# A change to a kernel

A Trainium2 kernel in Tile. Each change is traced through the code before it is run; then its result is given, and at the end why.

## The inputs

From the reference program:

~~~python
D_MODEL = 1024
BATCH = 1
SEQ = 256
DEPTH = 2
HEAD_DIM = 64
ROPE_DIM = HEAD_DIM // 4
ROPE_THETA = 500000.0
RMS_EPS = 1e-6
Q_BLOCK = 128
NEG_INF = -1e30
POS_BIG = 1e30
MOBA_HEADS = 6
MOBA_BLOCK = 256
MOBA_TOPK = 3
NSA_HEADS = 4
NSA_CMP_LEN = 32
NSA_CMP_STRIDE = 16
NSA_CMP_HIDDEN = 4 * HEAD_DIM
NSA_SLC_BLOCK = 64
NSA_SLC_TOPN = 16
NSA_WINDOW = 512
FOX_HEADS = 6
N_BRANCH = 3
MOBA_W = MOBA_HEADS * HEAD_DIM
NSA_W = NSA_HEADS * HEAD_DIM
FOX_W = FOX_HEADS * HEAD_DIM
IN_SPLITS = (MOBA_W,) * 4 + (NSA_W,) + (HEAD_DIM,) * 6 + (3 * NSA_HEADS, NSA_W) + (FOX_W,) * 3 + (FOX_HEADS, FOX_W, N_BRANCH * D_MODEL)
IN_COLS = sum(IN_SPLITS)
ATTN_SCALE = HEAD_DIM ** -0.5
kernel_name = "hybrid_moba_nsa_fox_gated"
_drawn_inputs = setup_inputs
def setup_inputs(seed: int = 0) -> dict:
    key = jax.random.key(seed)
    ks = jax.random.split(key, 16)
    f32 = jnp.float32
    def nrm(k, shape, scale):
        return jax.random.normal(k, shape, f32) * scale
    cmp_in = NSA_CMP_LEN * HEAD_DIM
    return {
        'x': nrm(ks[0], (BATCH, SEQ, D_MODEL), 1.0),
        'norm_g': 1.0 + nrm(ks[1], (DEPTH, D_MODEL), 0.02),
        'w_in': nrm(ks[2], (DEPTH, D_MODEL, IN_COLS), D_MODEL ** -0.5),
        'b_f': 3.0 + nrm(ks[3], (DEPTH, FOX_HEADS), 0.5),
        'b_gate': nrm(ks[4], (DEPTH, N_BRANCH * D_MODEL), 0.01),
        'moba_qk_g': 1.0 + nrm(ks[5], (DEPTH, 2, HEAD_DIM), 0.02),
        'nsa_q_g': 1.0 + nrm(ks[6], (DEPTH, HEAD_DIM), 0.02),
        'nsa_k_g': 1.0 + nrm(ks[7], (DEPTH, 3, HEAD_DIM), 0.02),
        'fox_qk_g': 1.0 + nrm(ks[8], (DEPTH, 2, HEAD_DIM), 0.02),
        'cmp_pe': nrm(ks[9], (DEPTH, 2, NSA_CMP_LEN, HEAD_DIM), 0.1),
        'cmp_w1': nrm(ks[10], (DEPTH, 2, cmp_in, NSA_CMP_HIDDEN), cmp_in ** -0.5),
        'cmp_w2': nrm(ks[11], (DEPTH, 2, NSA_CMP_HIDDEN, HEAD_DIM), NSA_CMP_HIDDEN ** -0.5),
        'w_up_moba': nrm(ks[12], (DEPTH, MOBA_W, D_MODEL), MOBA_W ** -0.5),
        'w_up_nsa': nrm(ks[13], (DEPTH, NSA_W, D_MODEL), NSA_W ** -0.5),
        'w_up_fox': nrm(ks[14], (DEPTH, FOX_W, D_MODEL), FOX_W ** -0.5),
        'w_out': nrm(ks[15], (DEPTH, D_MODEL, D_MODEL), D_MODEL ** -0.5),
    }
def setup_inputs(seed=0):
    import zlib
    import numpy as np
    out = dict(_drawn_inputs(seed))
    spreads = {}
    factors = {'norm_g': 6.865,
     'b_gate': 8.0,
     'moba_qk_g': 8.0,
     'nsa_q_g': 8.0,
     'nsa_k_g': 8.0,
     'fox_qk_g': 8.0,
     'cmp_pe': 4.179}
    for name, (base, spread) in spreads.items():
        noise = np.random.default_rng([zlib.crc32(name.encode()), seed]).standard_normal(out[name].shape)
        drawn = base * np.exp(spread * noise) if base else spread * noise
        out[name] = __import__('jax').numpy.asarray(drawn.astype(out[name].dtype))
    for name, factor in factors.items():
        out[name] = (out[name] * factor).astype(out[name].dtype)
    return out
~~~

## The kernel

This version passes the check below. Parts that the changes do not touch are left out, as marked.

~~~python
from contextlib import ExitStack
import numpy as np
import concourse.bass as bass
import concourse.tile as tile
from concourse import mybir
from concourse._compat import with_exitstack
F32 = mybir.dt.float32
F32R = mybir.dt.float32r
AF = mybir.ActivationFunctionType
ALU = mybir.AluOpType
AX = mybir.AxisListType
PSUM = bass.MemoryType.PSUM
S, D, L, HD = 256, 1024, 2, 64
KD = D // 128
NT = S // 128
EPS = 1e-6
THETA = 500000.0
SCALE = HD ** -0.5
MH, NH, FH = 6, 4, 6
CL, CS, CH = 32, 16, 256
NCMP = (S - CL) // CS + 1
NEG = -1e30
BIG = 3e38
C_MQ, C_MK, C_MV, C_MZ = 0, 384, 768, 1152
C_NQ, C_KW = 1536, 2048
C_FQ, C_FK, C_FV, C_FF = 2444, 2828, 3212, 3596
# ... lines 27 to 33 stand in the diff
    def rope(pos):
        ang = (pos.astype(np.float32)[:, None] * inv[None, :]).astype(np.float32).astype(np.float64)
# ... lines 36 to 42 stand in the diff
    end = np.arange(32) * CS + CL - 1
    ok = (end[None, :] <= t[:, None]) & (np.arange(32) < NCMP)[None, :]
    c, s = rope(t)
    for n in range(NT):
        r = slice(n * 128, n * 128 + 128)
        k[:, K_CMASK + n * 32:K_CMASK + n * 32 + 32] = np.where(ok[r], 0.0, NEG)
        k[:, K_CM01 + n * 32:K_CM01 + n * 32 + 32] = ok[r]
        k[:, K_COS + n * 16:K_COS + n * 16 + 16] = c[r]
        k[:, K_SIN + n * 16:K_SIN + n * 16 + 16] = s[r]
    c, s = rope(end[:NCMP])
    k[:NCMP, K_CROPE:K_CROPE + 16] = c
    k[:NCMP, K_CROPE + 16:K_CROPE + 32] = s
    for kv in range(2):
        for part in range(2):
            for j in range(NCMP):
# ... lines 58 to 70 stand in the diff
    pgs = ctx.enter_context(tc.tile_pool(name="pgs", bufs=18))
    wst = ctx.enter_context(tc.tile_pool(name="wst", bufs=3))
    wsp = ctx.enter_context(tc.tile_pool(name="wsp", bufs=6))
    wk = ctx.enter_context(tc.tile_pool(name="wk", bufs=2))
    sm = ctx.enter_context(tc.tile_pool(name="sm", bufs=2))
# ... lines 76 to 102 stand in the diff
    tri = tabs[:, K_TRI:K_TRI + 128]
# ... lines 104 to 137 stand in the diff
    nosync = mybir.DependencyInfo(mybir.DependencyClass.NoSync, mybir.DependencyReason.DATA)
    def after(i, others):
        for o in others:
            tc.add_manual_dep(i.ins, o.ins.name, nosync, reason="one table set after the other")
    clock = [0.0]
    running, waiting = [], []
    def unit(gen, deps=(), lag=1.5, limit=None):
        u = {"gen": gen, "deps": list(deps), "lag": lag, "limit": limit, "at": 0.0, "done": None}
        waiting.append(u)
        return u
    def advance(u):
        try:
            u["at"] = clock[0] + next(u["gen"])
        except StopIteration:
            u["done"] = clock[0]
            running.remove(u)
    def tick(us):
        clock[0] += us
# ... lines 156 to 165 stand in the diff
            advance(u)
    def finish(*us):
        while any(u["done"] is None for u in us):
            tick(0.25)
    AHEAD = 6
    tiles = []
    used = [0]
    def chunk(blocks, n):
        out_ = []
        for block in blocks:
            kk = max(b for _, b, _ in block)
            st = {"block": block, "n": n, "kk": kk}
            m = 1024 // n
            for k in range(0, kk, m):
                w_ = {"st": st, "k": k, "m": min(m, kk - k), "at": len(tiles)}
                tiles.append(w_)
                out_ += [(w_, i) for i in range(w_["m"])]
        return out_
    def split(w_):
        st = w_["st"]
        n, kk = st["n"], st["kk"]
        if "t" not in st:
            st["t"] = wst.tile([128, 2048], F32, name="st")
            v = st["t"][:, 0:kk * n].rearrange("p (k n) -> p k n", n=n)
            for a, b, src in st["block"]:
                if isinstance(src, tuple):
                    for r, s_ in src:
                        nc.sync.dma_start(v[r, a:b], s_)
                else:
                    nc.sync.dma_start(v[:, a:b], src)
        c = w_["m"] * n
        sv = st["t"][:, w_["k"] * n:w_["k"] * n + c]
        wh = wsp.tile([128, 1024], F32R, name="wh")
        wl = wsp.tile([128, 1024], F32R, name="wl")
# ... lines 200 to 210 stand in the diff
        return w[k0 * 128:k1 * 128, c0:c0 + n].rearrange("(k p) n -> p k n", p=128)
    def cols(w, c0, n):
        return chunk([[(0, 4, rows_of(w, 0, 4, c0, n))], [(0, 4, rows_of(w, 4, 8, c0, n))]], n)
    def mm3(ps, sh, sl, wh, wl, first, last):
        T.matmul(ps, sh, wh, start=first, stop=False)
        T.matmul(ps, sh, wl, start=False, stop=False)
# ... lines 217 to 227 stand in the diff
            mm3(ps[t][:, 0:n], act[t][0][:, k, :], act[t][1][:, k, :], h, lo, first, last)
            if order or t == NT - 1:
                tick(3 * n * 0.00042 * (1 if order else NT))
    def rsqrt(dst, src, mul, shape, pre=()):
        def tile_(nm):
            a = sm.tile([128, 16], F32, name=nm)[0:shape[0]]
            if len(shape) == 3:
                return a.rearrange("p (a b) -> p a b", a=shape[1])[:, :, 0:shape[2]]
            return a[:, 0:shape[1]]
        v, y, a = tile_("rs_v"), tile_("rs_y"), tile_("rs_a")
        V.tensor_scalar(v, src, mul, EPS, op0=ALU.mult, op1=ALU.add)
        after(A.activation(y, v, AF.Ln), pre)
        A.activation(y, y, AF.Exp, scale=-0.5)
        V.scalar_tensor_tensor(a, v, -0.5, y, op0=ALU.mult, op1=ALU.mult)
        V.tensor_tensor(a, a, y, op=ALU.mult)
        V.scalar_tensor_tensor(dst, a, 1.5, y, op0=ALU.add, op1=ALU.mult)
    def new_T():
        return [(pgs.tile([128, KD, 128], F32R, name="hT", tag="page"),
                 pgs.tile([128, KD, 128], F32R, name="lT", tag="page")) for _ in range(NT)]
    def transpose_split(dst, k0, blocks, gains=None):
        n = len(blocks)
        h, lo = dst[0][:, k0:k0 + n, :], dst[1][:, k0:k0 + n, :]
        ps = pat.tile([128, 512], F32, name="at")
        p3 = ps[:, 0:n * 128].rearrange("p (k c) -> p k c", k=n)
        for k in range(n):
            T.transpose(p3[:, k, :], blocks[k], ident)
        if gains is not None:
            f = wk.tile([128, 4, 128], F32, name="tmp", bufs=4)[:, 0:n]
            V.tensor_tensor(f, p3, gains[:, :, None].to_broadcast([128, n, 128]), op=ALU.mult)
            p3 = f
        A.activation(h, p3, AF.Copy)
        V.tensor_tensor(lo, p3, h.bitcast(F32), op=ALU.subtract)
# ... lines 260 to 263 left out
    def layer(l):
        w = w_in[l]
        sh = {}
        exps, sigs = [], []
        def begin():
            sh["pre"] = A.preload_act_table_set("natural_log_exp_and_others")
            after(sh["pre"], state["sigs"])
            sh["om"] = [pgs.tile([128, D], F32, name=f"om{i}", tag="page") for i in range(NT)]
            sh["ssq"] = sm.tile([128, NT], F32, name="ssq")
            sh["hT"] = new_T()
            sh["z"] = [pgs.tile([128, D], F32, name=f"z{t}", tag="page") for t in range(NT)]
        def start(t):
            yield 1.2 if l else 0
            for g in range(2):
                transpose_split(sh["hT"][t], g * 4, blocks_of(xs[t], g * 4, 4),
                                ngc[:, l * KD + g * 4:l * KD + g * 4 + 4])
                yield 0.1
        def start_r():
            for t in range(NT):
                A.activation(sh["om"][t], xs[t], AF.Square, accum_out=sh["ssq"][:, t:t + 1])
            sh["r"] = lay.tile([128, NT], F32, name="rt")
            rsqrt(sh["r"], sh["ssq"], 1.0 / D, (128, NT), [sh["pre"]])
        def rope_tables():
            sh["rtab"] = {}
            for key in ("nq", "ns", "nw", "mq", "mk"):
                g = gbc[:, gain_row(key, l), :]
                rt = lay.tile([128, NT, 2, 16], F32, name="rtab_" + key)
                cv = tabs[:, K_COS:K_COS + 32].rearrange("p (t c) -> p t c", t=NT)
                sv = tabs[:, K_SIN:K_SIN + 32].rearrange("p (t c) -> p t c", t=NT)
# ... lines 293 to 300 left out
        def sumsq(ss, ps, t, col, nh, h0=0):
# ... lines 302 to 319 left out
        def to_cols(q, dst, t, pairs, key):
            ps = pat.tile([128, 512], F32, name="at")
            p3 = ps[:, 0:pairs * 128].rearrange("p (k c) -> p k c", k=pairs)
            qf = q.rearrange("p h d -> p (h d)")
            for k in range(pairs):
                T.transpose(p3[:, k, :], qf[:, k * 128:(k + 1) * 128], ident)
            gr = gain_row(key, l)
            A.activation(dst[:, :, t * 128:(t + 1) * 128], p3, AF.Copy, scale=gcol[:, gr:gr + 1])
        def heads_scaled(ps, rr, col, nh, key):
            res = []
            for t in range(NT):
                q = wk.tile([128, 6, HD], F32, name="qn", bufs=4)[:, 0:nh]
                res.append(q)
# ... lines 333 to 337 left out
        def shared_scaled(ps, col, rr, i, key):
            res = []
            for t in range(NT):
                q = wk.tile([128, 6, HD], F32, name="qn", bufs=4)[:, 0:2]
                res.append(q)
                V.tensor_scalar(q, ps[t][:, col:col + HD][:, None, :].to_broadcast([128, 2, HD]),
                                rr[:, t, i:i + 1], None, op0=ALU.mult)
                rope(q, key, t, 2)
            return res
        def new_ss():
            return sm.tile([128, NT, 8], F32, name="ss")
        def qk_post(key):
            ps = sh["ps_" + key]
            sh["T_" + key] = pgs.tile([128, 3, S], F32, name="qkT", tag="page")
            ss = new_ss()
# ... lines 353 to 359 stand in the diff
        def v_post(key):
            ps = sh["ps_" + key]
            sh[key] = pgs.tile([128, NT, 384], F32, name="v", tag="page")
            for t in range(NT):
                evac(ps, t, 0, 384, sh[key][:, t, :])
            yield 0
        def attend(qT, kTf, vf, h, bank, hb, rsum, bias=False):
            lo = (h % 2) * HD
            wait = in_turn()
            ps = pat.tile([128, 512], F32, name="at")
            p = wk.tile([128, 384], F32, name="p")
            pt = wk.tile([128, 384], F32, name="pt")
            keys = [(t, 128 * (t + 1), ps[:, t * 128:t * 128 + 128 * (t + 1)]) for t in range(NT)]
            for t, nk, sp in keys:
                qs = slice(t * 128, (t + 1) * 128)
                T.matmul(sp, qT[lo:lo + HD, h // 2, qs], kTf(lo)[:, 0:nk], start=True, stop=not bias)
                if bias:
                    r = slice(lo, lo + 38)
                    T.matmul(sp, selr[r, h:h + 1].to_broadcast([38, 128]), cneg[r, 0:nk], start=False, stop=False)
                    T.matmul(sp, cpos[r, qs], selr[r, h:h + 1].to_broadcast([38, nk]), start=False, stop=True)
            for t, nk, sp in keys:
                u = wk.tile([128, 256], F32, name="u")[:, 0:nk]
                nm = sm.tile([128, 1], F32, name="nm", bufs=4)
                V.tensor_tensor_reduce(out=u, in0=sp, in1=tabs[:, K_MASK + 256 - nk:K_MASK + 256],
                                       scale=-SCALE, scalar=BIG, op0=ALU.add, op1=ALU.min, accum_out=nm)
                exps.append(A.activation(p[:, t * 128:t * 128 + nk], u, AF.Exp, bias=nm, scale=-1.0,
                                         accum_out=rsum[:, t, hb:hb + 1]))
            yield LAG_S
            pts = pat.tile([128, 512], F32, name="at")
            for s in range(3):
                T.transpose(pts[:, s * 128:(s + 1) * 128], p[:, s * 128:(s + 1) * 128], ident)
            V.tensor_copy(pt, pts[:, 0:384])
            yield LAG_P
            yield from wait()
            turn[1] += 1
            bank = bank()
            T.matmul(bank[:, 0, hb, :], pt[:, 0:128], vf(0), start=True, stop=True)
            T.matmul(bank[:, 1, hb, :], pt[:, 128:256], vf(0), start=True, stop=False)
            T.matmul(bank[:, 1, hb, :], pt[:, 256:384], vf(1), start=False, stop=True)
# ... lines 399 to 401 left out
        def in_turn():
            me = turn[0]
            turn[0] += 1
            def wait():
                while turn[1] != me:
                    yield 0.2
            return wait
        def group(nh, head, close, deps):
# ... lines 410 to 414 left out
            def run(i):
                if i == 0:
                    g["rsum"] = sm.tile([128, NT, 4], F32, name="rsum")[:, :, 0:nh]
                yield from head(i, bank, g["rsum"])
                if i == nh - 1:
                    close(g["bank"], g["rsum"])
            return [unit(run(i), deps, 1.5, HEADS) for i in range(nh)]
        def heads3(q, k, v, g, zc, bias, deps):
            def head(h3, bank, rsum):
                h = g * 3 + h3
                return attend(sh["T_" + q], lambda lo: sh["T_" + k][lo:lo + HD, h // 2, :],
# ... lines 426 to 432 left out
        def gated(bank, rsum, b, first=False):
            V.reciprocal(rsum, rsum)
            V.tensor_tensor(rsum, rsum, sh["ng"].rearrange("p t (h b) -> p t h b", b=3)[:, :, :, b], op=ALU.mult)
            for t in range(NT):
                o = sh["om"][t][:, 384:640].rearrange("p (h d) -> p h d", d=HD)
                g = rsum[:, t, :, None].to_broadcast([128, NH, HD])
                if first:
# ... lines 440 to 445 left out
        def nsa_heads(b, v, deps):
            def head(h, bank, rsum):
                return attend(sh["nqT"], lambda lo: sh["kT2"][lo:lo + HD, b, :], lambda kt: sh[v][:, kt, :],
                              h, bank, h, rsum)
            return group(4, head, lambda bank, rsum: gated(bank, rsum, b + 1, b == 0), deps)
        def post_a():
            ps = sh["ps_a"]
            sh["nqT"] = lay.tile([128, 2, S], F32, name="nqT")
            sh["kT2"] = lay.tile([128, 2, S], F32, name="kT2")
            sh["kv"] = lay.tile([128, NT, 128], F32, name="kv")
            sh["vsl"] = lay.tile([128, NT, HD], F32, name="vsl")
            ss = new_ss()
            for t in range(NT):
                evac(ps, t, 256, 128, sh["kv"][:, t, :])
                sumsq(ss, ps, t, 0, 4)
                sumsq(ss, ps, t, 384, 1, h0=4)
                evac(ps, t, 448, HD, sh["vsl"][:, t, :])
# ... lines 463 to 469 stand in the diff
            for t in range(NT):
                to_cols(ks[t], sh["kT2"][:, 0:1], t, 1, "ns")
                yield 0.2
        def post_b():
            ps = sh["ps_b"]
            sh["vw"] = lay.tile([128, NT, HD], F32, name="vw")
            sh["ng"] = lay.tile([128, NT, 12], F32, name="ng")
            ss = new_ss()
            for t in range(NT):
                sumsq(ss, ps, t, 0, 1)
                evac(ps, t, 64, HD, sh["vw"][:, t, :])
                evac(ps, t, 128, 12, sh["ng"][:, t, :])
                evac(ps, t, 140, 256, sh["z"][t][:, 384:640])
            ks = shared_scaled(ps, 0, head_factors(ss, 1), 0, "nw")
            ng = sh["ng"]
# ... lines 485 to 497 stand in the diff
            for v in range(2):
                zf = wk.tile([128, 16, 16], F32, name="zf", bufs=1)
                V.tensor_tensor(zf, ps[:, 0:S].rearrange("p (a b) -> p a b", b=16),
                                peT[:, l, v * 16:v * 16 + 16][:, None, :].to_broadcast([128, 16, 16]), op=ALU.add)
                for kv in range(2):
                    r = slice(kv * 64, kv * 64 + 64)
                    zh = Z[v][r, :, 2 * kv, :].rearrange("p o b -> p b o")
                    zl = Z[v][r, :, 2 * kv + 1, :].rearrange("p o b -> p b o")
                    A.activation(zh, zf[r], AF.Copy)
                    V.tensor_tensor(zl, zf[r], zh.bitcast(F32), op=ALU.subtract)
        def cmp_zeros():
            sh["Z"] = [pgs.tile([128, 16, 4, 16], F32R, name=f"Z{v}", tag="page") for v in range(2)]
            for z_ in sh["Z"]:
                for r, k in ((slice(0, 64), 2), (slice(64, 128), 0)):
                    G.tensor_copy(z_[r, :, k:k + 2, :], zer[r][:, :, None, None].to_broadcast([64, 16, 2, 16]))
        def load_w1(i):
            src = tuple((slice(kv * 64, kv * 64 + 64),
                         cmp_w1[l, kv, i * 8 * HD:(i + 1) * 8 * HD, :].rearrange("(i d) n -> d i n", d=HD))
                        for kv in range(2))
            return chunk([[(0, 8, src)]], CH)
        def mm_w1(b, ps):
# ... lines 519 to 521 left out
            for q in range(8):
                i = b * 8 + q
                h, lo = part(ps[q])
                c, j = divmod(i, 16)
                st = sh["Z"][c][:, j].rearrange("p k b -> p (k b)")[:, c:c + 63]
                T.matmul(U, st, h, start=i == 0, stop=False)
                T.matmul(U, st, lo, start=False, stop=i == CL - 1)
                if q % 4 == 3:
                    tick(8 * 0.11)
        def cmp_post():
            Us = wk.tile([64, CH], F32, name="zf", bufs=1)
            A.activation(Us[0:63], sh["U"][0:63, 0:CH], AF.Copy)
            yield 1.0
            ps = pat.tile([128, 512], F32, name="at")
            for c in range(2):
                T.matmul(ps[:, c * 32:c * 32 + 30], Us[0:63, c * 128:(c + 1) * 128],
                         tabs[0:63, K_SEL:K_SEL + 30], start=True, stop=True)
            hid = ps[:, 0:64].rearrange("p (c j) -> p c j", c=2)[:, :, 0:30]
            sg = sm.tile([128, 2, 30], F32, name="sg")
            hs = sm.tile([128, 2, 30], F32, name="hs")
# ... lines 542 to 544 left out
            V.tensor_tensor(hs, hid, sg, op=ALU.mult)
            yield 3.0
            ps = pat.tile([128, 512], F32, name="at")
            for kv in range(2):
                for c in range(2):
                    T.matmul(ps[0:NCMP, kv * HD:(kv + 1) * HD], hs[:, c, kv * NCMP:(kv + 1) * NCMP],
                             w2s[:, l, kv, c, :], start=c == 0, stop=c == 1)
# ... lines 552 to 560 left out
            V.tensor_tensor(kc, kc, ncg[0:NCMP, l, :][:, None, :].to_broadcast([NCMP, 2, HD]), op=ALU.mult)
            ra = sm.tile([16, 2, 16], F32, name="ra")[0:NCMP]
            rb = sm.tile([16, 2, 16], F32, name="rb")[0:NCMP]
            cr = tabs[0:NCMP, K_CROPE:K_CROPE + 32]
# ... lines 565 to 574 left out
            yield 6.0
            ps = pat.tile([128, 512], F32, name="at")
            T.transpose(ps[:, 0:NCMP], kc.rearrange("p a d -> p (a d)"), ident[0:NCMP, 0:NCMP])
# ... lines 578 to 580 left out
        def cmp_heads():
            wait = in_turn()
            wc = lay.tile([128, NT, 4], F32, name="wc")
            ucs, pcs = [], []
            for t in range(NT):
                ps = pat.tile([128, 512], F32, name="at")
                for hp in range(2):
                    T.matmul(ps[:, hp * 64:hp * 64 + 64], sh["nqT"][:, hp, t * 128:(t + 1) * 128],
                             sh["kcb"].rearrange("p a j -> p (a j)"), start=True, stop=True)
                s3 = ps[:, 0:128].rearrange("p (h j) -> p h j", j=32)
                uc = wk.tile([128, 4, 32], F32, name="uc")
                mc = sm.tile([128, 4], F32, name="mc")
                cm = tabs[:, K_CMASK + 32 * t:K_CMASK + 32 * t + 32]
                c1 = tabs[:, K_CM01 + 32 * t:K_CM01 + 32 * t + 32]
                V.tensor_tensor(uc, s3, cm[:, None, :].to_broadcast([128, 4, 32]), op=ALU.add)
                V.tensor_reduce(mc, uc, axis=AX.X, op=ALU.max)
                V.tensor_tensor(uc, uc, mc[:, :, None].to_broadcast([128, 4, 32]), op=ALU.subtract)
                exps.append(A.activation(uc, uc, AF.Exp, scale=SCALE))
                V.tensor_reduce(wc[:, t, :], uc, axis=AX.X, op=ALU.add)
                V.tensor_tensor(uc, uc, c1[:, None, :].to_broadcast([128, 4, 32]), op=ALU.mult)
                ucs.append(uc)
            yield LAG_S + 2.0
            for t in range(NT):
                pt = pat.tile([128, 512], F32, name="at")
                T.transpose(pt[:, 0:128], ucs[t].rearrange("p h j -> p (h j)"), ident)
                pc = wk.tile([128, 128], F32, name="pc")
                V.tensor_copy(pc, pt[:, 0:128])
                pcs.append(pc)
            yield LAG_P
            yield from wait()
            turn[1] += 1
            bank = new_bank(4)
            for t in range(NT):
                T.matmul(bank[:, t].rearrange("p h d -> p (h d)"), pcs[t], sh["vcb"].rearrange("p h d -> p (h d)"),
                         start=True, stop=True)
            gated(bank, wc, 0)
        def fz_post():
            ps = sh["ps_fz"]
            xf = sm.tile([128, NT, FH], F32, name="xf")
            mn = sm.tile([128, NT, FH], F32, name="mn")
            e = sm.tile([128, NT, FH], F32, name="e")
            d = sm.tile([128, NT, FH], F32, name="d")
            y = sm.tile([128, NT, FH], F32, name="y")
            for t in range(NT):
                V.scalar_tensor_tensor(xf[:, t, :], ps[t][:, 0:FH], sh["r"][:, t:t + 1], bfb[:, l, :],
# ... lines 626 to 628 left out
            exps.append(A.activation(e, e, AF.Exp))
            for t in range(NT):
                evac(ps, t, FH, 384, sh["z"][t][:, 640:1024])
# ... lines 632 to 641 left out
            yield 8.0
            ps = pat.tile([128, 512], F32, name="at")
            T.matmul(ps[0:FH, 0:128], y[:, 0, :], tri, start=True, stop=True)
            T.matmul(ps[0:FH, 128:256], y[:, 0, :], ones1, start=True, stop=False)
            T.matmul(ps[0:FH, 128:256], y[:, 1, :], tri, start=False, stop=True)
            cs = sm.tile([FH, S], F32, name="cs", bufs=1)
            A.activation(cs, ps[0:FH, 0:S], AF.Copy, scale=1.0 / SCALE)
            V.tensor_copy(cpos[0:FH], cs)
            hi = cpos[0:FH].bitcast(F32)
            for r in (0, 64):
                if r:
                    A.activation(cpos[r:r + FH], hi, AF.Copy)
                V.tensor_tensor(cpos[r + 32:r + 32 + FH], cs, hi, op=ALU.subtract)
                A.activation(cneg[r:r + FH], hi, AF.Copy, scale=-1.0)
                V.tensor_tensor(cneg[r + 32:r + 32 + FH], hi, cs, op=ALU.subtract)
        def load_gl(c):
            return cols(w, C_GL + c * 512, 512)
        def mm_gl(c, parts):
            bg = wk.tile([128, 512], F32, name="tmp", bufs=4)
            nc.sync.dma_start(bg, bcast(b_gate, l * 3 * D + c * 512, (0, 128), (1, 512)))
            ps = new_acc()
            dense(ps, sh["hT"], parts, 512)
# ... lines 664 to 666 left out
            for t in range(NT):
                if n == 0:
                    sh["gl"][t][b] = pgs.tile([128, D], F32, name=f"gl{t}", tag="page")
                V.scalar_tensor_tensor(sh["gl"][t][b][:, n * 512:(n + 1) * 512], ps[t],
                                       sh["r"][:, t:t + 1], bg, op0=ALU.mult, op1=ALU.add)
        def gate_out(c):
            if c == 0:
                sh["oT"] = new_T()
            for t in range(NT):
# ... lines 676 to 680 left out
                sigs.append(i)
                G.tensor_tensor(zc, zc, s_, op=ALU.mult)
                V.tensor_tensor(oc, oc, zc, op=ALU.mult)
            yield 5.0
            for t in range(NT):
                transpose_split(sh["oT"][t], c * 4, blocks_of(sh["om"][t], c * 4, 4))
                yield 0.2
        def gate_sig(b):
            for t in range(NT):
                i = A.activation(sh["gl"][t][b], sh["gl"][t][b], AF.Sigmoid)
                after(i, exps)
                sigs.append(i)
            yield 0
        def load_up(n):
            c = n * 512
            return chunk([
                [(0, 3, rows_of(w_up_moba[l], 0, 3, c, 512)), (3, 4, rows_of(w_up_nsa[l], 0, 1, c, 512))],
                [(0, 1, rows_of(w_up_nsa[l], 1, 2, c, 512)), (1, 4, rows_of(w_up_fox[l], 0, 3, c, 512))]], 512)
        def mm_up(n, parts):
            if n == 0:
                sh["mg"] = [pgs.tile([128, D], F32, name=f"mg{t}", tag="page") for t in range(NT)]
                sh["mT"] = new_T()
            for b, (k0, k1) in enumerate(((0, 3), (3, 5), (5, 8))):
                ps = new_acc()
                dense(ps, sh["oT"], parts[k0:k1], 512, ks=range(k0, k1))
# ... lines 706 to 709 left out
                        V.tensor_tensor(m, ps[t], g, op=ALU.mult)
                    else:
                        tmp = wk.tile([128, 512], F32, name="tmp", bufs=4)
                        V.tensor_tensor(tmp, ps[t], g, op=ALU.mult)
                        (G if b == 1 else V).tensor_tensor(m, m, tmp, op=ALU.add)
        def merged_T(n):
            yield 3.0
            for t in range(NT):
                transpose_split(sh["mT"][t], n * 4, blocks_of(sh["mg"][t], n * 4, 4))
                yield 0.2
        def load_out():
            wo = w_out[l]
            return [chunk([[(0, 4, rows_of(wo, 4 * kh, 4 * kh + 4, n * 512, 512))]], 512)
                    for kh in range(2) for n in range(2)]
        def mm_out(parts, between):
# ... lines 725 to 731 stand in the diff
            for n in range(2):
                for t in range(NT):
                    steps(0, n, t)
            for t in range(NT):
                for n in range(2):
                    steps(1, n, t)
                    xn = xs[t][:, n * 512:(n + 1) * 512]
                    V.tensor_tensor(xn, xn, acc[n][t], op=ALU.add)
                    if l == L - 1:
                        nc.sync.dma_start(out[0, t * 128:(t + 1) * 128, n * 512:(n + 1) * 512], xn)
                between(t)
# ... lines 743 to 749 stand in the diff
                name, b = o[:-1], int(o[-1])
                if name == "w":
                    parts[o] = load_w1(b)
                else:
                    c0, n = PROJ[name]
                    parts[o] = chunk([[(0, 4, rows_of(w, 4 * b, 4 * b + 4, c0, n))]], n)
            sh["gls"] = [load_gl(c) for c in range(6)]
            sh["ups"] = [load_up(n) for n in range(2)]
            sh["outs"] = load_out()
        def mm(o, starts=None):
            name = o[:-1]
            if name == "w":
                return mm_w1(int(o[-1]), parts[o])
            n, h = PROJ[name][1], int(o[-1])
            if h == 0:
                sh["ps_" + name] = new_acc()
            dense(sh["ps_" + name], sh["hT"], parts[o], n, h)
        def mm_first(starts):
            ps = sh["ps_a"] = new_acc()
# ... lines 769 to 775 stand in the diff
            yield 0
        def run(starts, following):
            mm_first(starts)
            start_r()
            if l == 0:
                small_loads()
                late_consts()
            rope_tables()
# ... lines 784 to 807 stand in the diff
            hm = heads3("mq", "mk", "mv", 0, 0, False, [uq, uk, uv])
            hm += heads3("mq", "mk", "mv", 1, 0, False, [uq, uk, uv])
            mm("fv0")
            mm("fv1")
            uv = unit(v_post("fv"))
            mm("fq0")
            mm("fq1")
            uq = unit(qk_post("fq"))
            mm("fz0")
            mm("fz1")
            uf = unit(fz_post())
            mm("fk0")
            mm("fk1")
            uk = unit(qk_post("fk"))
            hf = heads3("fq", "fk", "fv", 0, 640, True, [uq, uk, uv, uf])
            hf += heads3("fq", "fk", "fv", 1, 640, True, [uq, uk, uv, uf])
            every = hs + h2 + [hc] + hm + hf
# ... lines 825 to 827 left out
            g0, g1 = unit(gate_out(0)), unit(gate_out(1))
            unit(gate_sig(0))
            mm_gl(4, sh["gls"][4])
            unit(gate_sig(1))
            mm_gl(5, sh["gls"][5])
            unit(gate_sig(2))
            finish(g0, g1)
            mm_up(0, sh["ups"][0])
            m0 = unit(merged_T(0))
            mm_up(1, sh["ups"][1])
            m1 = unit(merged_T(1))
            finish(m0)
            state["sigs"] = sigs
            mm_out(sh["outs"], following)
            finish(m1)
        return {"queue": queue_loads, "begin": begin, "start": start, "run": run}
# ... lines 844 to 850 stand in the diff
            ly["begin"]()
        starts.append(unit(ly["start"](t), starts[-1:], 0.0))
    for t in range(NT):
        start(layers[0], t)
    for l in range(L):
        now = list(starts)
# ... lines 857 to 872 stand in the diff
    args.append(nc.dram_tensor("out_0_dram", (1, S, D), F32, kind="ExternalOutput").ap())
    with tile.TileContext(nc) as tc:
        trunk(tc, *args)
    r = run_bass_kernel_spmd(nc, [arrays], core_ids=[0])
    return r.results[0]["out_0_dram"]
~~~

## The check

Each version is built for the chip and then run in the instruction-level simulator with its race detector on. The run must end, and the outputs must be finite and agree with the reference within bounds. A version can fail by a data race, a semaphore race, a deadlock, NaN or inf, wrong values, a read of memory that it has not written, or a refusal by the build. The simulator fills memory that was never written with NaN and refuses most reads of bytes that still belong to an earlier tile. Tile gives a tile its slot at its first write; tiles of one tag take their slots in the order in which the code first writes them, while other ready work may be reordered; a deadlock over slots is found when the kernel is built.

## Change 1, to the kernel above

~~~diff
--- before.py
+++ after.py
@@ -27,7 +27,8 @@
 C_GL = 3986
 K_TRI, K_MASK, K_CMASK, K_CM01 = 0, 128, 384, 448
 K_COS, K_SIN, K_CROPE, K_SEL, K_E = 512, 544, 576, 608, 640
-K_END = 648
+K_GCOL, K_PET, K_W2, K_END = 648, 664, 728, 1240
+R_G, R_BF, R_NC, R_END = 0, 256, 268, 396
 def shape_tables():
     t = np.arange(S)
     inv = (np.float32(THETA) ** (-np.arange(0, 16, 2, dtype=np.float32) / np.float32(16))).astype(np.float32)
@@ -36,7 +37,7 @@
         c, s = np.cos(ang), np.sin(ang)
         return (np.concatenate([c, c], 1).astype(np.float32),
                 np.concatenate([-s, s], 1).astype(np.float32))
-    k = np.zeros((128, K_END), np.float32)
+    k = np.zeros((128, K_GCOL), np.float32)
     i = np.arange(128)
     k[:, K_TRI:K_TRI + 128] = i[:, None] <= i[None, :]
     k[:, K_MASK + 128:K_MASK + 256] = np.where(i[None, :] <= i[:, None], 0.0, NEG)
@@ -58,13 +59,25 @@
                 k[(kv * 2 + part) * 16 + j, K_SEL + kv * NCMP + j] = 1.0
     for h in range(FH):
         k[h::32, K_E + h] = 1.0
-    return np.eye(128, dtype=np.float32), k
+    return k
+def lay_out(inputs):
+    big = ("x", "w_in", "b_gate", "cmp_w1", "w_up_moba", "w_up_nsa", "w_up_fox", "w_out")
+    a = {n: np.ascontiguousarray(inputs[n]) for n in big}
+    a["first"] = np.concatenate([np.eye(128, dtype=np.float32), inputs["norm_g"].reshape(L * KD, 128).T], 1)
+    gains = np.concatenate([inputs[n].reshape(-1, HD) for n in ("moba_qk_g", "nsa_q_g", "nsa_k_g", "fox_qk_g")], 0)
+    a["small"] = np.concatenate([
+        shape_tables(),
+        np.concatenate([gains.T, gains.T], 0),
+        inputs["cmp_pe"].transpose(1, 3, 0, 2).reshape(128, L * CL),
+        inputs["cmp_w2"].reshape(L, 2, 2, 128, HD).transpose(3, 0, 1, 2, 4).reshape(128, -1)], 1)
+    a["row"] = np.concatenate([gains[:, 0:16].reshape(1, -1), inputs["b_f"].reshape(1, -1),
+                               inputs["nsa_k_g"][:, 0].reshape(1, -1)], 1)
+    return a
 @with_exitstack
-def trunk(ctx, tc, x, norm_g, w_in, b_f, b_gate, moba_qk_g, nsa_q_g, nsa_k_g, fox_qk_g,
-          cmp_pe, cmp_w1, cmp_w2, w_up_moba, w_up_nsa, w_up_fox, w_out, ident_d, tabs_d, out):
+def trunk(ctx, tc, x, w_in, b_gate, cmp_w1, w_up_moba, w_up_nsa, w_up_fox, w_out, first_d, small_d, row_d, out):
     nc = tc.nc
     V, A, G, T = nc.vector, nc.scalar, nc.gpsimd, nc.tensor
-    HEADS, LAG_S, LAG_P = 2, 3.0, 1.2
+    HEADS, LAG_S, LAG_P = 2, 3.5, 2.0
     ctx.enter_context(tc.manual_schedule(engines={mybir.EngineType.PE}))
     const = ctx.enter_context(tc.tile_pool(name="const", bufs=1))
     lay = ctx.enter_context(tc.tile_pool(name="lay", bufs=1))
@@ -76,27 +89,25 @@
     pacc = ctx.enter_context(tc.tile_pool(name="pacc", bufs=4, space=PSUM))
     pat = ctx.enter_context(tc.tile_pool(name="pat", bufs=3, space=PSUM))
     po = ctx.enter_context(tc.tile_pool(name="po", bufs=1, space=PSUM))
-    ident = const.tile([128, 128], F32, name="ident")
-    nc.scalar.dma_start(ident, ident_d)
-    xs = []
-    for t in range(NT):
-        xt = const.tile([128, D], F32, name=f"x{t}")
-        nc.sync.dma_start(xt, x[0, t * 128:(t + 1) * 128, :])
-        xs.append(xt)
-    rows = const.tile([L * KD, 128], F32, name="rows")
-    nc.scalar.dma_start(rows, norm_g.rearrange("l (k p) -> (l k) p", p=128))
+    first = const.tile([128, 144], F32, name="first")
+    nc.sync.dma_start(first, first_d)
+    ident, ngc = first[:, 0:128], first[:, 128:144]
+    xs = [const.tile([128, D], F32, name=f"x{t}") for t in range(NT)]
+    def load_x(t):
+        for h in range(2):
+            c = slice(h * 512, h * 512 + 512)
+            nc.sync.dma_start(xs[t][:, c], x[0, t * 128:(t + 1) * 128, c])
+    load_x(0)
     tabs = const.tile([128, K_END], F32, name="tabs")
-    grow = const.tile([16, 2, HD], F32, name="grow")
-    gbc = const.tile([128, 16, 16], F32, name="gbc")
-    ncg = const.tile([16, L, HD], F32, name="ncg")
-    bfb = const.tile([128, L, FH], F32, name="bfb")
-    per = const.tile([CL, L, 2, HD], F32, name="per")
-    w2s = const.tile([128, L, 2, 2, HD], F32, name="w2s")
+    row = const.tile([128, R_END], F32, name="row")
     ones1 = const.tile([128, 128], F32, name="ones1")
     zer = const.tile([128, 1], F32, name="zer")
-    gcol = const.tile([128, 16], F32, name="gcol")
-    peT = const.tile([128, L, CL], F32, name="peT")
-    ngc = const.tile([128, 16], F32, name="ngc")
+    gcol = tabs[:, K_GCOL:K_GCOL + 16]
+    peT = tabs[:, K_PET:K_PET + L * CL].rearrange("p (l i) -> p l i", l=L)
+    w2s = tabs[:, K_W2:K_END].rearrange("p (l v c d) -> p l v c d", l=L, v=2, c=2)
+    gbc = row[:, R_G:R_BF].rearrange("p (a b) -> p a b", a=16)
+    bfb = row[:, R_BF:R_NC].rearrange("p (l h) -> p l h", l=L)
+    ncg = row[:, R_NC:R_END].rearrange("p (l d) -> p l d", l=L)
     selr = const.tile([128, FH], F32R, name="selr")
     cpos = const.tile([128, S], F32R, name="cpos")
     cneg = const.tile([128, S], F32R, name="cneg")
@@ -104,34 +115,17 @@
     def bcast(src, off, *dims):
         return bass.AP(tensor=src.tensor, offset=src.offset + off, ap=[list(d) for d in dims])
     def small_loads():
-        nc.scalar.dma_start(tabs, tabs_d)
-        for r0, src, n in ((0, moba_qk_g, 4), (4, nsa_q_g, 2), (6, nsa_k_g, 6), (12, fox_qk_g, 4)):
-            nc.scalar.dma_start(grow[r0:r0 + n], bcast(src, 0, (HD, n), (0, 2), (1, HD)))
-            nc.scalar.dma_start(gbc[:, r0:r0 + n, :], bcast(src, 0, (0, 128), (HD, n), (1, 16)))
-        nc.scalar.dma_start(ncg, bcast(nsa_k_g, 0, (0, 16), (3 * HD, L), (1, HD)))
-        nc.scalar.dma_start(bfb, bcast(b_f, 0, (0, 128), (FH, L), (1, FH)))
-        nc.scalar.dma_start(per, cmp_pe.rearrange("l v i d -> i l v d"))
-        nc.scalar.dma_start(w2s, cmp_w2.rearrange("l v (c p) d -> p l v c d", p=128))
+        nc.sync.dma_start(tabs, small_d)
+        nc.sync.dma_start(row, bcast(row_d, 0, (0, 128), (1, R_END)))
     def gain_row(key, l):
         base, step = {"mq": (0, 2), "mk": (1, 2), "nq": (4, 1), "nc": (6, 3), "ns": (7, 3),
                       "nw": (8, 3), "fq": (12, 2), "fk": (13, 2)}[key]
         return base + l * step
-    def first_consts():
-        pg = pat.tile([128, 512], F32, name="at")
-        T.transpose(pg[:, 0:16], rows, ident[0:16, 0:16])
-        V.tensor_copy(ngc, pg[:, 0:16])
     def late_consts():
         V.memset(ones1, 1.0)
         G.memset(zer, 0.0)
-        pg = pat.tile([128, 512], F32, name="at")
-        T.transpose(pg[:, 0:16], grow.rearrange("p a d -> p (a d)"), ident[0:16, 0:16])
-        for l in range(L):
-            T.transpose(pg[:, 32 + l * 32:64 + l * 32],
-                        per[:, l].rearrange("p v d -> p (v d)"), ident[0:CL, 0:CL])
-        V.tensor_copy(gcol, pg[:, 0:16])
         for s in (0, 64):
             V.memset(gcol[s:s + 16, 0:12], 1.0)
-        V.tensor_copy(peT, pg[:, 32:96].rearrange("p (l i) -> p l i", l=L))
         G.tensor_copy(selr, tabs[:, K_E:K_E + FH])
         G.tensor_copy(cpos, zer.to_broadcast([128, S]))
         G.tensor_copy(cneg, zer.to_broadcast([128, S]))
@@ -156,10 +150,15 @@
         for u in list(running):
             if u["at"] <= clock[0]:
                 advance(u)
+        held = False
         for u in list(waiting):
+            if u["limit"] and held:
+                continue
             if any(d["done"] is None or d["done"] + u["lag"] > clock[0] for d in u["deps"]):
+                held = held or u["limit"] is not None
                 continue
             if u["limit"] and sum(r["limit"] is not None for r in running) >= u["limit"]:
+                held = True
                 continue
             waiting.remove(u)
             running.append(u)
@@ -200,11 +199,13 @@
         w_["h"], w_["l"] = wh[:, 0:c], wl[:, 0:c]
         A.activation(w_["h"], sv, AF.Copy)
         V.tensor_tensor(w_["l"], sv, w_["h"].bitcast(F32), op=ALU.subtract)
-    def part(p):
-        w_, i = p
-        while used[0] < min(w_["at"] + AHEAD, len(tiles)):
+    def prefetch(to):
+        while used[0] < min(to, len(tiles)):
             split(tiles[used[0]])
             used[0] += 1
+    def part(p, oldest=None):
+        w_, i = p
+        prefetch((w_ if oldest is None else oldest[0])["at"] + AHEAD)
         n = w_["st"]["n"]
         return w_["h"][:, i * n:(i + 1) * n], w_["l"][:, i * n:(i + 1) * n]
     def rows_of(w, k0, k1, c0, n):
@@ -217,11 +218,11 @@
         T.matmul(ps, sl, wh, start=False, stop=last)
     def new_acc():
         return [pacc.tile([128, 512], F32, name="acc") for _ in range(NT)]
-    def dense(ps, act, parts, n, half=0, ks=None, order=None):
+    def dense(ps, act, parts, n, half=0, ks=None, order=None, oldest=None):
         whole = ks is not None or len(parts) == KD
         ks = list(ks) if ks is not None else [half * 4 + i for i in range(len(parts))]
         for i, t in order or [(i, t) for i in range(len(parts)) for t in range(NT)]:
-            h, lo = part(parts[i])
+            h, lo = part(parts[i], oldest and (oldest if t < NT - 1 else parts[i]))
             k = ks[i]
             first = i == 0 if whole else k == 0
             last = i == len(parts) - 1 if whole else k == KD - 1
@@ -353,7 +354,7 @@
             for t in range(NT):
                 sumsq(ss, ps, t, 0, 6)
             qs = heads_scaled(ps, head_factors(ss, 6), 0, 6, key)
-            yield 6.0
+            yield 7.5
             for t in range(NT):
                 to_cols(qs[t], sh["T_" + key], t, 3, key)
                 yield 0.2
@@ -463,7 +464,7 @@
             rr = head_factors(ss, 5)
             qs = heads_scaled(ps, rr, 0, 4, "nq")
             ks = shared_scaled(ps, 384, rr, 4, "ns")
-            yield 7.0
+            yield 9.0
             for t in range(NT):
                 to_cols(qs[t], sh["nqT"], t, 2, "nq")
                 yield 0.2
@@ -485,13 +486,13 @@
             A.activation(ng, ng, AF.Exp, scale=-1.0)
             V.tensor_scalar(ng, ng, 1.0, None, op0=ALU.add)
             V.reciprocal(ng, ng)
-            yield 5.0
+            yield 8.0
             for t in range(NT):
                 to_cols(ks[t], sh["kT2"][:, 1:2], t, 1, "nw")
                 yield 0.2
         def cmp_tokens():
             Z = sh["Z"]
-            yield 0
+            yield 2.0
             ps = pat.tile([128, 512], F32, name="at")
             for t in range(NT):
                 T.transpose(ps[:, t * 128:(t + 1) * 128], sh["kv"][:, t, :], ident)
@@ -725,7 +726,7 @@
             acc = [new_acc() for _ in range(2)]
             def steps(kh, n, t):
                 for i in range(4):
-                    h, lo = part(parts[kh * 2 + n][i])
+                    h, lo = part(parts[kh * 2 + n][i], parts[2][0] if kh and not t else None)
                     k = kh * 4 + i
                     mm3(acc[n][t], sh["mT"][t][0][:, k, :], sh["mT"][t][1][:, k, :], h, lo, k == 0, k == KD - 1)
                     tick(3 * 0.215)
@@ -743,7 +744,7 @@
         parts = {}
         PROJ = {"a": (C_NQ, 512), "b": (C_KW, 396), "mq": (C_MQ, 384), "mk": (C_MK, 384), "mv": (C_MV, 384),
                 "mz": (C_MZ, 384), "fq": (C_FQ, 384), "fk": (C_FK, 384), "fv": (C_FV, 384), "fz": (C_FF, 390)}
-        ORDER = ["a0", "a1", "mv0", "mv1", "w0", "b0", "w1", "b1", "w2", "mq0", "w3", "mq1", "mz0", "mz1",
+        ORDER = ["a0", "a1", "mv0", "mv1", "b0", "w0", "b1", "w1", "mq0", "w2", "mq1", "w3", "mz0", "mz1",
                  "mk0", "mk1", "fv0", "fv1", "fq0", "fq1", "fz0", "fz1", "fk0", "fk1"]
         def queue_loads():
             for o in ORDER:
@@ -769,7 +770,8 @@
             for t in range(NT):
                 finish(starts[t])
                 for h in range(2):
-                    dense(ps, sh["hT"], parts[f"a{h}"], 512, h, order=[(i, t) for i in range(4)])
+                    dense(ps, sh["hT"], parts[f"a{h}"], 512, h,
+                          order=[(i, t) for i in range(4)], oldest=parts["a0"][0])
         def z_post():
             for t in range(NT):
                 evac(sh["ps_mz"], t, 0, 384, sh["z"][t][:, 0:384])
@@ -784,24 +786,27 @@
             cmp_zeros()
             ua = unit(post_a())
             mm("mv0")
-            uz = unit(cmp_tokens(), [ua])
+            uz = unit(cmp_tokens())
             mm("mv1")
             uv = unit(v_post("mv"))
+            mm("b0")
             finish(uz)
-            for o in ("w0", "b0", "w1", "b1"):
-                mm(o)
+            mm("w0")
+            mm("b1")
             ub = unit(post_b())
-            for o in ("w2", "mq0", "w3"):
-                mm(o)
-            uc = unit(cmp_post())
+            mm("w1")
+            mm("mq0")
+            mm("w2")
             mm("mq1")
             uq = unit(qk_post("mq"))
+            mm("w3")
+            uc = unit(cmp_post())
             hs = nsa_heads(0, "vsl", [ua, uc])
-            h2 = nsa_heads(1, "vw", [ua, ub] + hs)
+            h2 = nsa_heads(1, "vw", [ua, ub])
             mm("mz0")
             mm("mz1")
             unit(z_post())
-            hc = unit(cmp_heads(), [uc, ua] + hs, 1.5, HEADS)
+            hc = unit(cmp_heads(), [uc, ua], 1.5, HEADS)
             mm("mk0")
             mm("mk1")
             uk = unit(qk_post("mk"))
@@ -844,7 +849,6 @@
     layers = [layer(l) for l in range(L)]
     for ly in layers:
         ly["queue"]()
-    first_consts()
     starts = []
     def start(ly, t):
         if t == 0:
@@ -857,16 +861,10 @@
         starts.clear()
         nxt = layers[l + 1] if l + 1 < L else None
         layers[l]["run"](now, lambda t: nxt and start(nxt, t))
-_INS = ['x', 'norm_g', 'w_in', 'b_f', 'b_gate', 'moba_qk_g', 'nsa_q_g', 'nsa_k_g', 'fox_qk_g',
-        'cmp_pe', 'cmp_w1', 'cmp_w2', 'w_up_moba', 'w_up_nsa', 'w_up_fox', 'w_out']
 def kernel(**inputs):
     import concourse.bacc as bacc
     from concourse.bass_utils import run_bass_kernel_spmd
-    ident, tabs = shape_tables()
-    arrays = {n: np.ascontiguousarray(inputs[n]) for n in _INS}
-    arrays["ident"] = ident
-    arrays["tabs"] = tabs
-    arrays = {f"in_{n}_dram": a for n, a in arrays.items()}
+    arrays = {f"in_{n}_dram": np.ascontiguousarray(a) for n, a in lay_out(inputs).items()}
     nc = bacc.Bacc("TRN2", target_bir_lowering=False, num_devices=1)
     args = [nc.dram_tensor(n, a.shape, mybir.dt.from_np(a.dtype), kind="ExternalInput").ap()
             for n, a in arrays.items()]
~~~

### Trace

1. The diff, in order.
 - Constants: `K_END` goes from 648 to 1240, with new `K_GCOL`, `K_PET`, `K_W2` and `R_*` offsets.
 - `shape_tables` returns only `k`, 648 wide. `lay_out` packs `first`, `small` and `row` on the host. `trunk` takes 11 DRAM operands. `LAG_S` and `LAG_P` grow.
 - Constant tiles: `first`, `tabs` and `row` replace many small tiles; `xs` tiles are made by a comprehension and filled by `load_x(t)`.
 - `small_loads` becomes two DMAs; `first_consts` and the PE transposes of `late_consts` go.
 - `tick` gains `held`; `part`/`dense` gain `oldest`; `prefetch` is split out.
 - Lags in `qk_post`, `post_a`, `post_b` and `cmp_tokens` change. `ORDER` and `run` are reordered, and some unit deps go.
 - `mm_out` and `mm_first` pass `oldest`. `kernel` builds its arrays from `lay_out`.

2. Packed widths. `small` is 648 + 16 gains + 2·32 = 64 of pe + 2·2·2·64 = 512 of w2 = 1240 = `K_END`. The gain rows are 4 + 2 + 6 + 4 = 16, matching `gain_row` bases 0, 4, 6, 12. `row` is 16·16 = 256, + 12 = 268, + 128 = 396 = `R_END`. `first` is 128 + 16 = 144. Every DMA source has its tile's shape.

3. Packed order. `cmp_pe` (2,2,32,64) by `transpose(1, 3, 0, 2)` is (v, d, l, i), so partition = v·64+d and column = l·32+i, as the `peT` view reads it. `cmp_w2` reshaped to (l, v, c, p, d) and transposed to (p, l, v, c, d) matches `w2s`. `norm_g.reshape(16,128).T` has column l·8+k, and `start` reads `ngc[:, l * KD + g * 4:...]`. The values agree.

4. Argument order. The dict order is the eight names in `big`, then `first`, `small`, `row`; `trunk` lists x, w_in, b_gate, cmp_w1, three w_up, w_out, `first_d`, `small_d`, `row_d`, out. Position by position these match.

5. Who writes each new name before its first read? `first` is filled by `nc.sync.dma_start(first, first_d)`, ahead of the transposes that use `ident`. `tabs` and `row` are filled in `small_loads()`, called in `run` before `late_consts()` and `rope_tables()`. `V.memset(gcol[s:s + 16, 0:12], 1.0)` writes a piece of `tabs` after that DMA, and Tile orders the overlap.

6. Who writes `xs`? The old code looped `for t in range(NT)` and issued `nc.sync.dma_start(xt, x[0, t * 128:(t + 1) * 128, :])` for t = 0 and t = 1. The new code has `xs = [const.tile(...) for t in range(NT)]`, which writes nothing, and `load_x(t)`, whose inner loop h = 0, 1 covers columns 0..511 and 512..1023 of one t only. The call after it is `load_x(0)`. That fills x0. Is x1 loaded elsewhere?

7. Searching the added lines for `load_x` gives the definition and `load_x(0)`, nothing else. The natural sites are `queue_loads`, `start`, the loop `for t in range(NT): start(layers[0], t)`, `mm_first` and `run`. The hunks touching them add `oldest=parts["a0"][0]`, reordered `mm` and `unit` calls with fewer deps, and the removal of `first_consts()`, but no `load_x`. `prefetch` calls only `split(tiles[...])`, which fills `wst`, `wh` and `wl`.

8. Could an unprinted line call it? `load_x` is created by this diff, and a line outside the hunks belongs to the earlier version, where the loads stood inline. The hunk offsets also chain with no gap: +13 at line 76, +11 at 104, -6 at 156, -1 at 200, +1 from 217 to 769, +2 at 784, +5 at 844, +4 at 857. No hidden hunk holds a second call.

9. First reads of x1. `start(layers[0], 1)` appends a unit; the ticks in `mm_first` advance it, by `finish(starts[t])` for t = 1 at the latest, and it runs `transpose_split(sh["hT"][1], 0, blocks_of(xs[1], 0, 4), ...)`. Those PE transposes read x1 as their data operand. `start_r` then runs `A.activation(sh["om"][t], xs[t], AF.Square, accum_out=...)` for t = 1. The first line that writes x1 is in `mm_out`: `V.tensor_tensor(xn, xn, acc[n][t], op=ALU.add)`, at the end of layer 0, and it reads the same bytes itself. Hence every early read of x1 finds 128 × 1024 floats that no instruction has written, on every schedule. A tile takes its slot at its first write, so those reads also precede the slot.

10. Weight ring, `wsp` with 6 slots per name. With n = 512, m = 2, so a0 is tiles 0, 1 and a1 is 2, 3. With `oldest` at 0, `prefetch(0 + 6)` splits tiles 0..5 during t = 0, which includes a1. At t = 1 `oldest` becomes `parts[i]`, so tile 6 comes only after tile 0's last pass has begun. In `mm_out`, kh = 1 and t = 0 holds at `parts[2][0]`+6, covering that part's two tiles and the next two. No tile is replaced before its last use.

11. Load order against use: `ORDER` runs a0 a1 mv0 mv1 b0 w0 b1 w1 mq0 w2 mq1 w3 mz0, and `run` calls `mm` in the same sequence. `uz` lost its dep on `ua`, but `ua` has no deps and starts at the first tick of `mm("mv0")`, before `uz` is made, so `post_a` makes and fills `sh["kv"]` first. That suspicion ends here.

12. `held` stops a limited unit from passing an earlier limited one. `group` members, `hc` and the bank turns then start in list order. `uc` is unlimited and precedes `hs`, so `held` does not stop it. The `in_turn` waits follow the same order; the inside of `group` is partly left out, and nothing printed there closes a cycle.

13. Weighing: host packing, argument order, weight ring and unit order hold. The missing load of x1 is certain and is met at the second row tile's transposes, before anything else in the changed code could go wrong. NaN would follow if the read were let through, but the read itself is what should be reported first. The forecast is a read of memory never written.

Verdict before the run: it reads memory that it has not written, or goes out of bounds (chance of passing: 3 in 100).

### Result

The version produced NaN or inf.

~~~text
NonfiniteError: at_163 has 65536 nan elements, 100%
~~~

## Trying a fix

Steps 6 to 9 found it: `load_x(0)` stands alone, so x1 is never loaded. The 65536 NaN elements of `at_163` equal one 128 × 512 `at` tile, likely four transposed blocks of x1. The missing `load_x(1)` must precede `start(layers[0], 1)`; beside its twin it does.

~~~diff
--- before.py
+++ after.py
@@ -99,4 +99,5 @@
             nc.sync.dma_start(xs[t][:, c], x[0, t * 128:(t + 1) * 128, c])
     load_x(0)
+    load_x(1)
     tabs = const.tile([128, K_END], F32, name="tabs")
     row = const.tile([128, R_END], F32, name="row")
~~~

Both halves of x1 are then written by DMA before any transpose or Square reads them, and Tile orders those reads after the loads. The tile `x1` already has its place in `const`, so no space is added. The remaining risk is a second fault behind the NaN, in the reordered units or the `oldest` prefetch; the packed shapes, the orders of use and the weight ring check out, so a pass is likely. Chance of passing: 88 in 100.

The patched version passed the check.

The pass confirms that the second `load_x` call cures the fault, and that no second fault lay behind it under this check; the patched version was not run on a chip. The cause's "must precede `start(layers[0], 1)`" is false: `start(layers[0], 1)` only queues a unit, and no unit advances before `run`, so nothing reads x1 until then. A call after the two `start` calls would also serve. The patch gives up no part of the change.

## Why change 1 failed

The rule comes from the check as stated: the simulator fills memory never written with NaN, and allocating a tile writes nothing. Each row tile therefore needs its own load ahead of its first read in program order. In the earlier passing kernel, the loop `for t in range(NT):` allocated each tile and issued its DMA in one body, so neither could be left out alone.

A chip would be harmed. Rows 128 to 255 of `x` never reach SBUF, so x1 would hold whatever bytes were there, feeding the normalisation, the projections and the residual. The code settles this; it was not run on a chip.

The trace in hindsight. Steps 6 to 9 had the cause right, and step 7, finding only `load_x(0)`, decided it. Step 13 is false on how it shows: "the read itself is what should be reported first". The read was let through and the check reported NaN. Step 9's "those reads also precede the slot" led to no reported refusal, and the result settles nothing more about the slot. Step 1's "11 DRAM operands" counts the inputs alone; with `out`, `trunk` takes twelve. Step 8's offsets, recounted against the hunk headers, hold. Steps 10 to 12 are not contradicted, and the patched version keeps those `oldest` and `held` lines; step 12 rested partly on left-out lines of `group`.

To carry over. When a loop that allocates and loads tiles is split into an allocating comprehension and a load helper, list the helper's calls and check that every index is loaded before its first read.
